# A change to a kernel

A Trainium2 kernel in raw Bass. Each change is traced through the code before it is run; then its result is given, and at the end why.

## The inputs

From the reference program:

~~~python
D_MODEL = 1024
BATCH = 1
SEQ = 256
DEPTH = 2
CTX_LEN = 256
GRID_W = 64
N_MIXERS = 4
Q_BLOCK = 128
ROPE_THETA = 10000.0
NORM_EPS = 1e-6
N_MOD = 9
D_FF = 2816
NEG_INF = -1e30
DA_QK_DIM = 64
DA_HEADS = D_MODEL // (2 * DA_QK_DIM)
DA_V_DIM = 2 * DA_QK_DIM
DA_QKV = 2 * DA_HEADS * 2 * DA_QK_DIM + DA_HEADS * DA_V_DIM
GA_HEAD_DIM = 128
GA_HEADS = D_MODEL // GA_HEAD_DIM
GA_KV_HEADS = 2
MLA_HEADS = 16
MLA_Q_RANK = 256
MLA_KV_RANK = 128
MLA_NOPE_DIM = 64
MLA_ROPE_DIM = 32
MLA_V_DIM = 64
SWA_HEAD_DIM = 64
SWA_HEADS = D_MODEL // SWA_HEAD_DIM
SWA_KV_HEADS = 2
WINDOW = 128
BAND = Q_BLOCK + 2 * WINDOW
ROPE_THETA_2 = 500000.0
ROPE_DIM = 16
DSA_HEADS = 8
DSA_HEAD_DIM = 64
DSA_NOPE_DIM = DSA_HEAD_DIM - ROPE_DIM
DSA_KV_RANK = 128
DSA_V_DIM = 64
IDX_HEADS = 4
IDX_DIM = 64
INDEX_TOPK = 256
SB_HEADS = 8
SB_HEAD_DIM = 64
ML_HEADS = 4
ML_HEAD_DIM = 128
ML_CHUNK = 64
ML_CONV = 4
N_BRANCHES = 3
BRANCH_WIDTH = 512
DSA_Q_WIDTH = DSA_HEADS * DSA_HEAD_DIM
def setup_inputs(seed=0):
    out = dict(first_inputs(seed))
    for name, value in second_inputs(seed + 1).items():
        if name != "x":
            out[name + "_2"] = value
    return out
def setup_inputs(seed=0):
    import zlib
    import numpy as np
    out = dict(_drawn_inputs(seed))
    spreads = {}
    factors = {'da_subln': 4.095,
     'ga_q_norm': 8.0,
     'ga_k_norm': 8.0,
     'dsa_kv_norm_w_2': 8.0,
     'ml_i_bias_2': 182.065,
     'ml_f_bias_2': 3.047,
     'ml_norm_w_2': 8.0,
     'norm_w_2': 4.714,
     'final_norm_w_2': 22.691}
    for name, (base, spread) in spreads.items():
        noise = np.random.default_rng([zlib.crc32(name.encode()), seed]).standard_normal(out[name].shape)
        drawn = base * np.exp(spread * noise) if base else spread * noise
        out[name] = __import__('jax').numpy.asarray(drawn.astype(out[name].dtype))
    for name, factor in factors.items():
        out[name] = (out[name] * factor).astype(out[name].dtype)
    return out
~~~

## The kernel

This version passes the check below. Parts that the changes do not touch are left out, as marked.

~~~python
from contextlib import ExitStack
import math
import numpy as np
import concourse.bass as bass
from concourse import mybir
F32 = mybir.dt.float32
F32R = mybir.dt.float32r
ACT = mybir.ActivationFunctionType
ALU = mybir.AluOpType
AX = mybir.AxisListType
P = 128
D = 1024
KC = D // P
S = 256
TT = 2 * S
DEPTH = 2
GRID_W = 64
N_MOD = 9
D_FF = 2816
FT = D_FF // P
EPS = 1e-6
DA_HEADS, DA_QK, DA_V = 8, 64, 128
LAMBDA_INIT = 0.8 - 0.6 * math.exp(-0.3 * 0)
GA_HEADS, GA_KV, GA_HD = 8, 2, 128
PARTS2 = dict(dsa_q=512, ckv=128, krope=16, idx_q=256, idx_k=64, idx_w=4, dsa_z=512, sb_q=512,
              sb_k=512, sb_v=512, sb_z=512, ml_qk=1024, ml_v=512, ml_i=4, ml_f=4, ml_o=512,
              ml_z=512, merge=3072)
ROPE = 16
DSA_HEADS, DSA_HD, DSA_R, DSA_NOPE = 8, 64, 128, 48
IDX_HEADS, TOPK = 4, 64
SB_HEADS, SB_HD = 8, 64
ML_HEADS, ML_HD, ML_TAPS = 4, 128, 4
BRANCHES, BW = 3, 512
NRING = 4
SLOT = 16 * P
HALF = 8 * P
NW = 3
NH = 3
ADA = 3 * KC // 2
NEG = -1e30
OUT_OF_REACH = -3.0e38
TAKEN = -3.4e38
FFN_SUBS = (0, 2, 3, 5)
ADA_AFTER = [[1] * 20 + [2] * 2, [1] * 20 + [2] * 2, [1] * 12 + [0] * 10, [0] * FT]
FFN_MODS = [2, 2, 1, 0]
OUT_BANK = [4, 6, 7, 0, 1, 2, 3, 5]
def slot_kinds():
    kinds = ["a"] * ADA
    def ffn(f):
        for j in range(FT):
            kinds.append("w")
            kinds.extend("a" * ADA_AFTER[f][j])
        kinds.extend("w" * (FT // 2))
    ffn(0)
    kinds.extend("w" * 16)
    ffn(1)
    ffn(2)
    kinds.extend("w" * 10)
    ffn(3)
    kinds.extend("w" * (47 * DEPTH))
    return kinds
KINDS = slot_kinds()
NSLOTS = len(KINDS)
HALF_SLOT = [n for n, k in enumerate(KINDS) if k == "w" for _ in range(2)]
# ... lines 65 to 70 stand in the diff
COL_AT = {}
_n = 0
for _name, _w in COLS.items():
    COL_AT[_name] = _n
    _n += _w
NCOLS = _n
TABS = dict(swap_pair=P, ident=P, ones=P)
HTABS = dict(swap_half=P, neg_tri=P, neg_ones=P, strict01=384, strictneg=384, incl01=384,
             causalneg=P, causalfar=P, sel=512)
TAB_AT = {}
for _tabs in (TABS, HTABS):
    _n = 0
    for _name, _w in _tabs.items():
        TAB_AT[_name] = _n
        _n += _w
NTABS, NHTABS = sum(TABS.values()), sum(HTABS.values())
T_READY_1 = 5 * 2 * 2 * KC + 2 * KC
T_READY_END = T_READY_1 + KC * (DEPTH + 1)
GATE_ROWS = dict(idx_w=0, ml_i=32, ml_f=64)
ACC_STEPS = 2 * KC - 1
SM_UNIT, SM_NLAM, SM_SUBG, SM_LAM, SM_GCOL, SM_TOP, SM_LN = 0, 60, 61, 62, 64, 80, 96
def program(nc, wk, x_in, cols_in, tabs_in, htabs_in, trig_in, uk_in, uv_in, out):
    with ExitStack() as ctx:
        def sem(name):
            return ctx.enter_context(nc.semaphore(name))
        top = nc.SBUF_PARTITION_SIZE_BYTES
        base = (nc.sbuf_base + 63) // 64 * 64
        at = {"fixed": base}
        def place(region, name, cols, dtype=F32):
            t = nc.alloc_sbuf_tensor_at(name, [P, cols], dtype, offset=at[region])
            at[region] += (cols * 4 + 31) // 32 * 32
            return t
        ring = place("fixed", "ring", NRING * SLOT)
        w_hi = place("fixed", "w_hi", NW * HALF, F32R)
        w_lo = place("fixed", "w_lo", NW * HALF, F32R)
        behind_h = at["fixed"] + KC * S * 4
        hT = place("fixed", "hT", KC * TT)
        cols = place("fixed", "cols", NCOLS + NCOLS % 2)
        tabs = place("fixed", "tabs", NTABS)
        htabs = place("fixed", "htabs", NHTABS)
        trig = place("fixed", "trig", 2 * S)
        cond = place("fixed", "cond", 2 * KC)
        modt = place("fixed", "modt", 6 * 48)
        modA = place("fixed", "modA", 6 * 16)
        modC = place("fixed", "modC", 6 * 16)
        small = place("fixed", "small", 256)
        rstd = place("fixed", "rstd", TT)
        phases = at["fixed"]
        at["first"] = phases
        u_hi = place("first", "u_hi", KC * TT, F32R)
        u_lo = place("first", "u_lo", KC * TT, F32R)
        uT = place("first", "uT", KC * TT)
        hr = place("first", "hr", 2 * TT)
        acc = hr
        at["mixer"] = at["ffn"] = at["first"]
        yT = place("mixer", "yT", KC * TT)
        sq = place("mixer", "sq", KC * TT)
        mix = place("mixer", "mix", 30 * S)
        hidden = place("ffn", "hidden", FT * TT)
        h_hi = place("ffn", "h_hi", NH * TT, F32R)
        h_lo = place("ffn", "h_lo", NH * TT, F32R)
        at["osq"] = phases + KC * TT * 4
        osq = place("osq", "osq", KC * TT)
        at["qk"] = at["first"]
        qk = place("qk", "qk", 16 * TT)
        at["second"] = phases
        uh2 = place("second", "uh2", KC * S, F32R)
        ul2 = place("second", "ul2", KC * S, F32R)
        conv = place("second", "conv", 8 * S)
        pad = place("second", "pad", 9 * S)
        ckv = place("second", "ckv", S)
        kr = place("second", "kr", S)
        ik = place("second", "ik", S)
        iq = place("second", "iq", 2 * S)
        sbq = place("second", "sbq", 4 * S)
        sbk = place("second", "sbk", 4 * S)
        sbv = place("second", "sbv", 4 * S)
        at["br_hi"] = at["second"]
        dq = place("second", "dq", 4 * S)
        qabs = place("second", "qabs", 8 * S)
# ... lines 151 to 172 left out
        assert at["behind_h"] <= behind_h + KC * S * 4
        assert max(at.values()) <= top, (max(at.values()), top)
# ... lines 175 to 180 left out
        whi_ready = sem("whi_ready")
        wlo_ready = sem("wlo_ready")
# ... lines 183 to 240 left out
        def ringed(slot, a, b):
            n = (slot % NRING) * SLOT
            return ring[:, n + a:n + b]
        def half_hi(h, a, b):
            n = (h % NW) * HALF
            return w_hi[:, n + a:n + b]
        def half_lo(h, a, b):
            n = (h % NW) * HALF
            return w_lo[:, n + a:n + b]
# ... lines 250 to 260 left out
        block = ctx.enter_context(nc.Block())
        @block.sync
        def _(sp):
            sp.dma_start(cols[:, 0:NCOLS], cols_in).then_inc(const_ready, 16)
            sp.dma_start(tabs[:, :], tabs_in).then_inc(const_ready, 16)
            sp.dma_start(hT[:, :], x_in).then_inc(const_ready, 16)
            n = 0
            def load(count):
                nonlocal n
                for _ in range(count):
                    if n >= NRING:
                        before = n - NRING
                        if KINDS[before] == "w":
                            sp.wait_ge(wlo_ready, 2 * NTH_OF_KIND[before])
                        else:
                            sp.wait_ge(acc_ready, NTH_OF_KIND[before])
                    sp.dma_start(ringed(n, 0, SLOT), wk[n * P:(n + 1) * P, :]).then_inc(w_ready[n % NRING], 16)
                    n += 1
            load(ADA)
            sp.dma_start(htabs[:, :], htabs_in).then_inc(htabs_ready, 16)
            sp.dma_start(trig[:, :], trig_in[0]).then_inc(trig_ready, 16)
            load(FT + 2 * ADA + FT // 2 + 16 + 4)
            sp.wait_ge(rope_ready, 16)
            sp.dma_start(trig[:, :], trig_in[1]).then_inc(trig_ready, 16)
            load(FT + 2 * ADA + FT // 2 - 4 + FT + ADA + FT // 2 + 10 + 4)
            sp.wait_ge(rope_ready, 26)
            sp.dma_start(trig[:, :], trig_in[2]).then_inc(trig_ready, 16)
            load(FT + FT // 2 - 4 + 8)
            for lay in range(DEPTH):
                if lay:
                    sp.wait_ge(b2["o_pair"], 12 * lay - 8)
                else:
                    sp.wait_ge(h_ready, 5 * 2 * KC + KC)
                sp.dma_start(wuk[:, :], uk_in[lay]).then_inc(uw_ready, 16)
                sp.dma_start(wuv[:, :], uv_in[lay]).then_inc(uw_ready, 16)
                load(47 if lay == 0 else 39)
            assert n == NSLOTS
            sp.wait_ge(t_ready, T_READY_END)
            sp.dma_start(out, uT[:, 0:KC * S]).then_inc(out_done, 16)
            sp.wait_ge(out_done, 16)
        @block.tensor
        def _(pe):
# ... lines 303 to 311 left out
            def weights(h):
                pe.wait_ge(wlo_ready, h + 1)
# ... lines 314 to 325 left out
            def column(bank, T, xh, xl, stride, ready=None, seen=0, per=1):
                nonlocal H
                for k in range(KC):
# ... lines 329 to 331 left out
                    last = three(bank[:, 0:T], half_hi(H, k * P, (k + 1) * P), half_lo(H, k * P, (k + 1) * P),
# ... lines 333 to 355 left out
            def ffn_in(T, f):
                tile = 0
                for j in range(FT):
# ... lines 359 to 366 left out
                    for _ in range(ADA_AFTER[f][j]):
                        ada_slot(tile)
                        tile += 2
            def ffn_out(T):
                nonlocal H, hids
                for j in range(FT):
# ... lines 373 to 376 left out
                    for m in range(KC):
# ... lines 378 to 385 left out
                        last = three(ps[OUT_BANK[m]][:, 0:T], half_hi(H, m * P, (m + 1) * P),
                                     half_lo(H, m * P, (m + 1) * P), h_h, h_l, j == 0, j == FT - 1)
# ... lines 388 to 396 left out
            def values(toks, xh=u_hi, xl=u_lo, stride=TT, after=None):
                nonlocal H, parts
                for t in range(toks):
# ... lines 400 to 402 left out
                    for k in range(KC):
# ... lines 404 to 407 left out
                        mm(bank, x_h, half_hi(h, n, n + 256), start=k == 0, stop=False)
                        mm(bank, x_l, half_hi(h, n, n + 256), start=False, stop=False)
                        last = mm(bank, x_h, half_lo(h, n, n + 256), start=False, stop=k == KC - 1)
# ... lines 411 to 559 left out
            for lay in range(DEPTH):
# ... lines 561 to 709 left out
                for g in range(BRANCHES):
                    for half in range(4):
# ... lines 712 to 714 left out
                        for t in range(2):
                            bank = bank_v()[:, 0:S]
                            for k in range(4):
                                last = three(bank, half_hi(H, (t * 4 + k) * P, (t * 4 + k + 1) * P),
                                             half_lo(H, (t * 4 + k) * P, (t * 4 + k + 1) * P),
# ... lines 720 to 730 left out
            assert H == HALVES
        @block.scalar
        def _(act):
            f = nc.scalar.activation
            H = K = a = v = parts = 0
# ... lines 736 to 746 left out
            def high():
                nonlocal K
                if K < HALVES:
                    n = HALF_SLOT[K]
                    act.wait_ge(w_ready[n % NRING], 16 * (n // NRING + 1))
                    f(half_hi(K, 0, HALF), ringed(n, K % 2 * HALF, (K % 2 + 1) * HALF), ACT.Copy).then_inc(whi_ready, 1)
                    K += 1
# ... lines 754 to 867 left out
            for sub in range(6):
# ... lines 869 to 871 left out
                if sub == 0:
                    for _ in range(NW):
# ... lines 874 to 943 left out
            for lay in range(DEPTH):
# ... lines 945 to 999 left out
                    act.wait_ge(b2["qabs"], 8 * lay + h + 1)
                    f(tile(qabs, h), bankA[a % 2][:, 0:S], ACT.Copy).then_inc(a_free, 1)
                    a += 1
                specs = []
                for h in range(DSA_HEADS):
                    for qt in range(2):
                        def spec(b, i, nk=P * (qt + 1)):
                            if i is None:
                                return ps[5 + b][:, 0:nk], tile(pt, b, 0, nk)
                            return tile(prob, b, 0, nk), tile(prob, b, 0, nk)
                        specs.append(spec)
                softmax_units(specs, 1, 1.0, lambda h, bank: f(tile(olat, h), bank[:, 0:S], ACT.Copy))
                def branch_high(j):
                    act.wait_ge(b2["br_ready"], 12 * lay + j + 1)
                    f(tile(br_hi, j), tile(zt, j), ACT.Copy).then_inc(b2["brhi_ready"], 1)
                for h in range(SB_HEADS + 1):
                    n = 8 * lay + h
                    if h < SB_HEADS:
                        act.wait_ge(b2["z_full"], n + 1)
                        if h >= 2:
                            act.wait_ge(b2["sp"], n - 1)
                        step(f(sx(h % 2, 1), ps[h % 2][:, 0:384], ACT.Abs))
                        step(f(sx(h % 2, 1), sx(h % 2, 1), ACT.Exp, scale=-1.0))
                        f(sx(h % 2, 1), sx(h % 2, 1), ACT.Ln, bias=col("one")).then_inc(b2["soft"], 1)
                    if h:
                        act.wait_ge(b2["lga"], n)
                        f(sx((h - 1) % 2, 2), sx((h - 1) % 2, 2), ACT.Exp).then_inc(b2["a_ready"], 1)
                    if 1 <= h <= 4:
                        branch_high(h - 1)
                act.wait_ge(b2["gcol_ready"], lay + 1)
                f(small[:, SM_LN + 40:SM_LN + 48], small[:, SM_GCOL + 8:SM_GCOL + 16], ACT.Exp,
                  scale=-1.0).then_inc(b2["mx"], 1)
                for h in range(ML_HEADS):
                    act.wait_ge(b2["mdist"], 4 * lay + h + 1)
                    f(sx(h % 2, 2), sx(h % 2, 0), ACT.Exp, scale=-1.0).then_inc(b2["mw"], 1)
                    branch_high(4 + h)
                act.wait_ge(b2["mln_var"], lay + 1)
                rms_inverse(small[:, SM_LN + 24:SM_LN + 32], small[:, SM_LN + 16:SM_LN + 24],
                            ML_HD).then_inc(b2["mln_rstd"], 1)
                for h in range(ML_HEADS):
                    branch_high(8 + h)
                for g in range(BRANCHES):
                    for half in range(4):
                        used()
                        if g == BRANCHES - 1:
                            for m in (2 * half, 2 * half + 1):
                                act.wait_ge(b2["mixed"], KC * lay + m + 1)
                                f(tile(uh2, m), tile(mixed, m), ACT.Copy).then_inc(b2["mixhi"], 1)
                v += 24
                parts += 12
                for m in range(KC):
                    used()
                v += KC
            squares(S, v_free, v - KC, 1, sq2, S)
            norm(S)
            assert H == K == HALVES
        @block.vector
        def _(dve):
            ts, tt, stt = nc.vector.tensor_scalar, nc.vector.tensor_tensor, nc.vector.scalar_tensor_tensor
            H = K = a = v = parts = 0
            steps = norms = mods = 0
            t_n = u_n = rots = hns = units = hids = 0
            adas = o_n = 0
            def mark(ins):
                nonlocal steps
                ins.then_inc(dve_step, 1)
                steps += 1
            def step(ins):
                mark(ins)
                dve.wait_ge(dve_step, steps)
            def modulation(sub, n):
                nonlocal mods
                lay, k = sub // 3, sub % 3
                m = modt[:, sub * 48:(sub + 1) * 48]
                step(tt(m, bankM[:, n:n + 48], col("ada_b", (lay * 72 + k * 24) * 2, 48), ALU.add))
                g = (lay * 6 + 2 * k) * 16
                mark(stt(modA[:, sub * 16:(sub + 1) * 16], m[:, 16:32], 1.0, col("norm_g", g, 16),
                         ALU.add, ALU.mult))
                stt(modC[:, sub * 16:(sub + 1) * 16], m[:, 32:48], 1.0 if k == 1 else 0.5,
                    col("norm_g", g + 16, 16), ALU.mult, ALU.mult).then_inc(mod_ready, 1)
# ... lines 1080 to 1086 stand in the diff
                    K += 1
            def pre(sub, T):
                nonlocal norms, t_n, u_n
                norms += 1
                dve.wait_ge(mod_ready, sub + 1)
                dve.wait_ge(rstd_ready, norms)
                def low_part(j):
                    c, s = divmod(j, T // S)
                    dve.wait_ge(u_ready, u_n + j + 1)
                    piece = slice(c * TT + s * S, c * TT + (s + 1) * S)
                    shift = modt[:, sub * 48 + 2 * c + s:sub * 48 + 2 * c + s + 1]
                    stt(u_lo[:, piece], uT[:, piece], shift, u_hi[:, piece].bitcast(F32),
                        ALU.add, ALU.subtract).then_inc(ulo_ready, 1)
                behind = 3
                pieces = KC * (T // S)
                for j in range(pieces):
                    c, s = divmod(j, T // S)
                    if j >= behind:
                        low_part(j - behind)
                    n = c * TT + s * S
                    k = sub * 16 + 2 * c + s
                    stt(uT[:, n:n + S], hT[:, n:n + S], modA[:, k:k + 1], rstd[:, s * S:(s + 1) * S],
                        ALU.mult, ALU.mult).then_inc(t_ready, 1)
                    t_n += 1
                    if sub == 0 and j in (2, 5, 8):
                        low()
                for j in range(pieces - behind, pieces):
                    low_part(j)
                u_n += pieces
            def post(sub, T):
                nonlocal norms, t_n
                norms += 1
                dve.wait_ge(rstd_ready, norms)
                pieces = [(c, s) for c in range(KC) for s in range(T // S)]
                behind = 2
                for j in range(len(pieces) + behind):
                    if j < len(pieces):
                        c, s = pieces[j]
                        n = c * TT + s * S
                        k = sub * 16 + 2 * c + s
                        stt(yT[:, n:n + S], yT[:, n:n + S], modC[:, k:k + 1], rstd[:, s * S:(s + 1) * S],
                            ALU.mult, ALU.mult).then_inc(t_ready, 1)
                    if j >= behind:
                        c, s = pieces[j - behind]
                        n = c * TT + s * S
                        to = c * S if sub == 5 else n
                        dve.wait_ge(t_ready, t_n + j - behind + 1)
                        if sub == 5:
                            dve.wait_ge(h_ready, 5 * 2 * KC + (c // 2 + 1 if c else 0))
                        tt(hT[:, to:to + S], hT[:, n:n + S], yT[:, n:n + S], ALU.add).then_inc(h_ready, 1)
                t_n += len(pieces)
            def ada_acc():
                nonlocal adas
                slot = ADA_SLOT[adas]
                if adas >= 2:
                    dve.wait_ge(ada_done, adas - 1)
                dve.wait_ge(w_ready[slot % NRING], 16 * (slot // NRING + 1))
                n = (adas % 2) * 4 * P
                for k in range(KC):
                    w = ringed(slot, 2 * k * P, 2 * (k + 1) * P)
                    for c in range(2):
                        to = acc[:, n + c * 2 * P:n + (c + 1) * 2 * P]
                        by = cond[:, 2 * k + c:2 * k + c + 1]
                        if k:
                            dve.wait_ge(acc_step, adas * ACC_STEPS + 2 * k + c - 1)
                        last = stt(to, w, by, to, ALU.mult, ALU.add) if k else ts(to, w, by, None, ALU.mult)
                        if (k, c) == (KC - 1, 1):
                            last.then_inc(acc_ready, 1)
                        else:
                            last.then_inc(acc_step, 1)
                adas += 1
            def ffn(T, nth):
                nonlocal H, a, v, hids
                def hidden_low(j):
                    nonlocal hids
                    b = hids % NH * TT
                    dve.wait_ge(hhi_ready, hids + 1)
                    tt(h_lo[:, b:b + T], hidden[:, j * T:(j + 1) * T], h_hi[:, b:b + T].bitcast(F32),
                       ALU.subtract).then_inc(hlo_ready, 1)
                    hids += 1
                for j in range(FT):
                    for _ in range(ADA_AFTER[nth][j]):
# ... lines 1169 to 1195 left out
            def lows(n):
                nonlocal H, a
                for _ in range(n):
# ... lines 1199 to 1256 left out
            stt(small[:, SM_NLAM:SM_NLAM + 1], small[:, SM_LAM + 1:SM_LAM + 2], LAMBDA_INIT,
                small[:, SM_LAM:SM_LAM + 1], ALU.subtract, ALU.subtract).then_inc(lam_ready, 1)
# ... lines 1259 to 1263 left out
            for sub in range(6):
# ... lines 1265 to 1268 left out
                elif sub == 1:
# ... lines 1270 to 1288 left out
                    def head_low(h):
# ... lines 1290 to 1293 left out
                        tt(u_lo[:, b], uT[:, b], u_hi[:, b].bitcast(F32), ALU.subtract).then_inc(olo_ready, 1)
# ... lines 1295 to 1302 left out
                else:
# ... lines 1304 to 1315 left out
                    specs = [(lambda b, i: ps[2 * b][:, :], None,
                              lambda b: [mix[:, GA_PROB + b * 512:GA_PROB + (b + 1) * 512]]) for _ in GA_UNITS]
                    softmax_units(specs, 1, GA_HD ** -0.5)
                    for h in range(GA_HEADS):
                        dve.wait_ge(o_free, DA_HEADS + h + 1)
                        b = slice(h * TT, h * TT + S)
                        tt(u_lo[:, b], uT[:, b], u_hi[:, b].bitcast(F32), ALU.subtract).then_inc(olo_ready, 1)
# ... lines 1323 to 1325 left out
            for lay in range(DEPTH):
# ... lines 1327 to 1334 left out
                for c in range(KC + behind):
# ... lines 1336 to 1339 left out
                    if c >= behind:
                        u_n += 1
                        dve.wait_ge(u_ready, u_n)
                        tt(tile(ul2, c - behind), tile(t2, c - behind), tile(uh2, c - behind).bitcast(F32),
                           ALU.subtract).then_inc(ulo_ready, 1)
# ... lines 1345 to 1366 left out
                step(stt(rows(6), rows(6), 0.0, rows(0), ALU.min, ALU.subtract))
                step(nc.vector.tensor_tensor_scan(rows(5), rows(7),
                                                  rows(6), 0.0, ALU.mult, ALU.add))
                step(tt(rows(2), rows(1), rows(5), ALU.subtract))
# ... lines 1371 to 1428 left out
                def branch_low(j):
                    dve.wait_ge(b2["brhi_ready"], 12 * lay + j + 1)
                    tt(tile(br_lo, j), tile(zt, j), tile(br_hi, j).bitcast(F32), ALU.subtract)\
# ... lines 1432 to 1458 left out
                def ml_dist(h):
# ... lines 1460 to 1464 left out
                    mark(ts(sx(h % 2, 0, 0, S), ps[2 + h % 2][:, 0:S], small[:, g:g + 1], 0.0, ALU.subtract, ALU.max))
                    ts(sx(h % 2, 0, S, P), ps[2 + h % 2][:, P:S], small[:, g + 4:g + 5], 0.0, ALU.subtract,
# ... lines 1467 to 1495 left out
                    ml_weigh(h)
                    if h + 1 < ML_HEADS:
                        ml_dist(h + 1)
                    ml_divide(h)
                    branch_low(4 + h)
                hb = sbq[:, :].rearrange("p (g e) -> p g e", e=P)
                wb = sbk[:, :].rearrange("p (g e) -> p g e", e=P)
                L = SM_LN
                dve.wait_ge(b2["mo_free"], 4 * lay + 4)
                step(nc.vector.tensor_reduce(small[:, L:L + 8], hb, AX.X, ALU.add))
                step(ts(small[:, L + 8:L + 16], small[:, L:L + 8], 1.0 / P, None, ALU.mult))
                for g in range(8):
                    mark(ts(sbq[:, g * P:(g + 1) * P], sbq[:, g * P:(g + 1) * P], small[:, L + 8 + g:L + 9 + g], None,
                            ALU.subtract))
                dve.wait_ge(dve_step, steps)
                step(tt(sbk[:, :], sbq[:, :], sbq[:, :], ALU.mult))
                nc.vector.tensor_reduce(small[:, L + 16:L + 24], wb, AX.X, ALU.add).then_inc(b2["mln_var"], 1)
                for j in range(4):
                    mark(tt(tile(zt, 8 + j), tile(zt, 8 + j), tile(zt, 12 + j), ALU.mult))
                dve.wait_ge(b2["mln_rstd"], lay + 1)
                for g in range(8):
                    last = ts(sbq[:, g * P:(g + 1) * P], sbq[:, g * P:(g + 1) * P], small[:, L + 24 + g:L + 25 + g], None,
                              ALU.mult)
                    if g < 7:
                        mark(last)
                last.then_inc(b2["mh_ready"], 1)
                dve.wait_ge(dve_step, steps)
                dve.wait_ge(b2["mt_done"], lay + 1)
                for h in range(ML_HEADS):
                    stt(tile(zt, 8 + h), ps[5 + h // 2][:, (h % 2) * S:(h % 2 + 1) * S],
                        col("mln", lay * 4 + h), tile(zt, 8 + h), ALU.mult, ALU.mult)\
                        .then_inc(b2["br_ready"], 1)
                for h in range(ML_HEADS):
                    branch_low(8 + h)
                def mixed_low(m):
                    dve.wait_ge(b2["mixhi"], KC * lay + m + 1)
                    tt(tile(ul2, m), tile(mixed, m), tile(uh2, m).bitcast(F32), ALU.subtract)\
                        .then_inc(b2["mixlo"], 1)
                for g in range(BRANCHES):
                    for m in range(KC):
                        if m % 2:
                            H += 1
                            dve.wait_ge(half_done, H)
                        else:
                            parts += 1
                            dve.wait_ge(part_done, parts)
                        gate = tile(merge, g * KC + m)
                        to = tile(mixed, m)
                        if g:
                            part = tile(tmp, m % 2)
                            tt(part, bankV[v % 2][:, 0:S], gate, ALU.mult).then_inc(v_free, 1)
                            v += 1
                            dve.wait_ge(v_free, v)
                            last = tt(to, to, part, ALU.add)
                            if g == BRANCHES - 1:
                                last.then_inc(b2["mixed"], 1)
                            else:
                                mark(last)
                        else:
                            tt(to, bankV[v % 2][:, 0:S], gate, ALU.mult).then_inc(v_free, 1)
                            v += 1
                        if m % 2:
                            low()
                        if g == BRANCHES - 1 and m >= 2:
                            mixed_low(m - 2)
                    dve.wait_ge(dve_step, steps)
                    dve.wait_ge(v_free, v)
                mixed_low(KC - 2)
                mixed_low(KC - 1)
                for m in range(KC):
                    H += 1
                    dve.wait_ge(half_done, H)
                    tt(tile(hT, m), bankV[v % 2][:, 0:S], tile(hT, m), ALU.add).then_inc(v_free, 1)
                    v += 1
                    low()
            norms += 1
            dve.wait_ge(rstd_ready, norms)
            dve.wait_ge(v_free, v)
            for c in range(KC):
                stt(uT[:, c * S:(c + 1) * S], tile(hT, c), col("final", c), rstd[:, 0:S],
# ... lines 1576 to 1582 stand in the diff
        self.n = 0
    def slot(self, *tiles):
        at = 0
        for w, c0, c1 in tiles:
            k, width = w.shape[0] // P, c1 - c0
            to = self.a[self.n, :, at:at + k * width].reshape(P, k, width)
            to[...] = w[:, c0:c1].reshape(k, P, width).transpose(1, 0, 2)
            at += k * width
        self.n += 1
    def tiles(self, w, c0, c1):
        for c in range(c0, c1, 2 * P):
            self.slot((w, c, c + P), (w, c + P, c + 2 * P))
    def values(self, w, c0, c1):
        for c in range(c0, c1, 2 * P):
            self.slot((w, c, c + 2 * P))
def pack_weights(z):
    wk = Stream()
    pending = []
    def ada(sub):
        lay, k = sub // 3, sub % 3
        return [(z["ada_w"][lay], c) for c in range(3 * k * D, 3 * (k + 1) * D, 2 * P)]
    def mod_slot():
        w, c = pending.pop(0)
        wk.slot((w, c, c + 2 * P))
    def ffn(f, mods):
        lay, half = divmod(f, 2)
        w_in, w_out = z["ffn_w_in"][lay, half], z["ffn_w_out"][lay, half]
        pending.extend(mods)
        for j in range(FT):
            wk.slot((w_in, j * P, (j + 1) * P), (w_in, D_FF + j * P, D_FF + (j + 1) * P))
            for _ in range(ADA_AFTER[f][j]):
                mod_slot()
        for k in range(0, FT, 2):
            wk.slot((w_out[k * P:(k + 1) * P], 0, D), (w_out[(k + 1) * P:(k + 2) * P], 0, D))
    pending.extend(ada(0))
    for _ in range(ADA):
        mod_slot()
    ffn(0, ada(1) + ada(2))
    w = z["da_w_in"][0]
    wk.tiles(w, 0, 2 * D)
    wk.values(w, 2 * D, 3 * D)
    wk.tiles(z["da_w_out"][0], 0, D)
    ffn(1, ada(3) + ada(4))
    ffn(2, ada(5))
    w = z["ga_w_in"][0]
    wk.tiles(w, 0, D + 2 * P)
    wk.values(w, D + 2 * P, D + 4 * P)
    wk.tiles(z["ga_w_out"][0], 0, D)
    ffn(3, [])
    at = dict(zip(PARTS2, np.cumsum([0] + list(PARTS2.values()))))
    for lay in range(DEPTH):
        w = z["w_in_2"][lay]
        def part(k):
            return w[:, at[k]:at[k] + PARTS2[k]]
        odd = np.zeros((D, 4 * P), np.float32)
        odd[:, 0:P] = part("ckv")
        for half in (0, 64):
            odd[:, P + half:P + half + ROPE] = part("krope")
            odd[:, 2 * P + half:2 * P + half + 64] = part("idx_k")
        for k, to in GATE_ROWS.items():
            odd[:, 3 * P + to:3 * P + to + 4] = part(k)
        wk.tiles(odd, 0, 4 * P)
        for k in ("idx_q", "dsa_q", "sb_q", "sb_k", "ml_qk"):
            wk.tiles(w, at[k], at[k] + PARTS2[k])
        wk.values(w, at["sb_v"], at["sb_v"] + 512)
        wk.values(w, at["ml_v"], at["ml_v"] + 512)
        for k in ("dsa_z", "sb_z", "ml_z", "ml_o", "merge"):
            wk.tiles(w, at[k], at[k] + PARTS2[k])
        for g in range(BRANCHES):
            b = z["w_branch_2"][lay, g]
            for c in range(0, D, 4 * P):
                wk.slot(*[(b, c + t * P, c + (t + 1) * P) for t in range(4)])
        wk.tiles(z["w_out_2"][lay], 0, D)
    assert wk.n == NSLOTS
    return wk.a.reshape(-1, SLOT)
def pack_columns(z):
    def chunks(v):
        return v.reshape(-1, P).T
    def twice(v):
        return np.repeat(chunks(v), 2, axis=1)
# ... lines 1663 to 1665 left out
    bias = np.zeros((P, DEPTH), np.float32)
# ... lines 1667 to 1673 left out
    assert all(parts[k].shape == (P, n) for k, n in COLS.items())
    return np.concatenate([parts[k] for k in COLS], 1)
def tables():
# ... lines 1677 to 1710 left out
    assert all(out[k].shape == (P, n) for t in (TABS, HTABS) for k, n in t.items())
    return [np.concatenate([out[k] for k in t], 1).astype(f) for t in (TABS, HTABS)] + [trig]
def kernel(**inputs):
# ... lines 1714 to 1719 left out
    uk = np.zeros((DEPTH, P, 4 * P), np.float32)
# ... lines 1721 to 1723 left out
    uv = z["w_dsa_uv_2"].reshape(DEPTH, P, DSA_HEADS * 64)
# ... lines 1725 to 1734 left out
~~~

## The check

Each version is built for the chip and then run in the instruction-level simulator with its race detector on. The run must end, and the outputs must be finite and agree with the reference within bounds. A version can fail by a data race, a semaphore race, a deadlock, NaN or inf, wrong values, a read of memory that it has not written, or a refusal by the build. The simulator fills memory that was never written with NaN and refuses most reads of bytes that still belong to an earlier tile.

## Change 1, to the kernel above

~~~diff
--- before.py
+++ after.py
@@ -65,6 +65,7 @@
 ADA_SLOT = [n for n, k in enumerate(KINDS) if k == "a"]
 NTH_OF_KIND = [KINDS[:n + 1].count(k) for n, k in enumerate(KINDS)]
 HALVES = len(HALF_SLOT)
+BLOCK2 = HALVES - 94 * DEPTH
 COLS = dict(cond=KC * 2, ada_b=DEPTH * 72 * 2, norm_g=DEPTH * 6 * KC * 2, lam=4, subln=1, gaq=1,
             gak=1, norm2=DEPTH * KC, final=KC, kvn=DEPTH, mln=DEPTH * 4, conv=DEPTH * ML_TAPS * 8,
             gate_bias=DEPTH, eps=1, one=1)
@@ -1080,7 +1081,7 @@
                 mods += 1
             def low():
                 nonlocal K
-                if K < HALVES:
+                if K < BLOCK2:
                     dve.wait_ge(whi_ready, K + 1)
                     tt(half_lo(K, 0, HALF), ringed(HALF_SLOT[K], K % 2 * HALF, (K % 2 + 1) * HALF),
                        half_hi(K, 0, HALF).bitcast(F32), ALU.subtract).then_inc(wlo_ready, 1)
@@ -1576,7 +1577,13 @@
                     ALU.mult, ALU.mult).then_inc(t_ready, 1)
                 t_n += 1
             assert t_n == T_READY_END
-            assert H == K == HALVES
+            assert H == HALVES and K == BLOCK2
+        @block.gpsimd
+        def _(pool):
+            for k in range(BLOCK2, HALVES):
+                pool.wait_ge(whi_ready, k + 1)
+                nc.gpsimd.tensor_tensor(half_lo(k, 0, HALF), ringed(HALF_SLOT[k], k % 2 * HALF, (k % 2 + 1) * HALF),
+                                        half_hi(k, 0, HALF).bitcast(F32), ALU.subtract).then_inc(wlo_ready, 1)
 class Stream:
     def __init__(self):
         self.a = np.empty((NSLOTS, P, SLOT), np.float32)
~~~

### Trace

1. The diff, hunk by hunk.
- Hunk 1 adds `BLOCK2 = HALVES - 94 * DEPTH`, a host constant.
- Hunk 2 bounds the vector engine's `low()` at `K < BLOCK2`. It touches `w_lo`, reads of `ring` and `w_hi`, the wait on `whi_ready` and the increment of `wlo_ready`.
- Hunk 3 changes the final assert and adds a GpSimd block that performs `low` for halves `BLOCK2..HALVES-1`. Each waits for `whi_ready >= k + 1` and increments `wlo_ready`.

2. The constant. `slot_kinds` ends with `"w" * (47 * DEPTH)`, and each "w" slot gives two halves: 94 per layer, 188 in all. BLOCK2 is therefore the first half of the second block. The 22 halves before it are the output weights of `ffn(3)`, since FT // 2 = 11 slots. Half BLOCK2-22+j belongs to output step j. The vector engine still calls `low()` in both layers, so K stops exactly at BLOCK2 and the assert holds.

3. Operand legality. `half_lo`, `ringed` and `half_hi(...).bitcast(F32)` are SBUF tiles of 128 x 1024 4-byte elements. The Trainium skill bars GpSimd from PSUM and lists TENSOR_TENSOR among its work. Shapes and dtypes equal those of the old vector instruction. No memory is added. Closed.

4. Is the ring data present when GpSimd reads it? The scalar engine's `high()` waits on `w_ready[n % NRING]`, then its copy increments `whi_ready`. GpSimd waits for that count, so both the DMA data and the high part are ordered before it. For the last half, `whi_ready >= HALVES` is reached, because the scalar block asserts K == HALVES. Closed.

5. Can GpSimd overwrite `w_lo` while TensorE reads it? Half k shares slot k % 3 with k-3. The scalar engine overwrites `w_hi` at the same index, after the release of half k-3 in `used()`, whose body is left out. The printed structure gives three initial highs under `for _ in range(NW)` and then one per consumed half. If `half_done` sits on the last of the `three` products, the `w_lo` reads are covered through `whi_ready`. GpSimd cannot go ahead of the scalar engine, so no separate fault appears here.

6. Does the ring refill respect GpSimd's read? Sync waits for `wlo_ready >= 2 * NTH_OF_KIND[before]`. In steady state in block 2 only GpSimd increments it, so the count covers both halves of the old slot. Consecutive GpSimd instructions do not read each other's output, so the skill's warning about Q7 cores does not bite: each completion joins all eight cores before the semaphore update.

7. At the handover, who can meet a count of `wlo_ready`? Write B for BLOCK2. The vector engine owes increments 1..B, and GpSimd adds B+1 onward. GpSimd's first instruction waits only for `whi_ready >= B + 1`. Question: does that imply `wlo_ready >= B` already?

8. Trace backward. `high(B)` runs when the slot of half B-3 is released: TensorE has finished half B-3, output step j = 19. That half required `pe.wait_ge(wlo_ready, h + 1)`, which is B-2. So the vector increments through B-2 are implied. Increments B-1 (half B-2) and B (half B-1) are not implied by this chain. `high(B-2)` and `high(B-1)` are finished, but `low(B-2)` and `low(B-1)` may still be queued or running on the vector engine.

9. Could another edge order them? The vector engine runs three lows up front and then one per finished half, so `low(B-1)` comes after half B-4 is released. TensorE's half B-3 also needs the hidden low part of step 19, but with NH = 3 its buffer permits it right after step 16, before `low(B-2)` and `low(B-1)`. The scalar lines of the feed-forward are left out, so a wait there cannot be excluded outright; nothing printed supplies one, and neither added line waits on `wlo_ready` or `dve_step`.

10. Follow the values. `wlo_ready` is B-2; the vector engine is late with `low(B-2)`. GpSimd finishes half B and makes it B-1. TensorE's wait for half B-2, `wlo_ready >= B-1`, passes although `w_lo` slot (B-2) % 3 still holds half B-5. Likewise the wait for B can be met by B-1 vector increments plus one from GpSimd. Sync's ring wait for the last `ffn(3)` slot, also value B, has the same weakness. In the old code all increments came from one in-order queue, so each count named one half.

11. Typical timing may hide it: the vector engine is normally ahead by two halves and values may come out right. Ordering by timing is still no ordering for the detector. Any data fault would be a consequence of the mistaken count, so the semaphore fault is met first. No cycle arises: all B + 188 increments are eventually made, and GpSimd waits only on the scalar engine.

12. Forecast: the new block's data accesses are otherwise covered, but the transfer of `wlo_ready` from the vector engine to GpSimd at half B lacks an edge. A semaphore race is expected. The remaining doubt is an unseen scalar-side wait on late vector work.

Verdict before the run: it fails with a semaphore race (chance of passing: 12 in 100).

### Result

The version failed with a semaphore race.

~~~text
SemaphoreRace: Pool (I-26283) increments semaphore 105:wlo_ready from 316 to 317 and is not ordered after PE (I-10535)'s wait for it >= 315, which can be met by DVE (I-24686) (incremented it to 315) and also by this update: on hardware the wait may pass after either.
~~~

## Trying a fix

Steps 8 and 10 found it: BLOCK2 is 316, so Pool's 316-to-317 update is half 316's, and PE's wait for 315 guards half 314. Pool must wait for DVE's last count, 316; one wait before its loop also covers the waits for 316.

~~~diff
--- before.py
+++ after.py
@@ -1581,4 +1581,5 @@
         @block.gpsimd
         def _(pool):
+            pool.wait_ge(wlo_ready, BLOCK2)
             for k in range(BLOCK2, HALVES):
                 pool.wait_ge(whi_ready, k + 1)
~~~

Every Pool increment now follows all 316 vector increments, so no count up to 316 can be met by Pool. The vector engine's first 316 lows need nothing from Pool, so no cycle is likely, and no memory is added. The remaining risk is a second fault: in block 2 the old vector lows also ordered TensorE and the scalar engine behind vector work, and some left-out line may have leaned on that. Chance of passing: 75 in 100.

The patched version passed the check.

The run confirms that the missing order was at the handover and that no second fault lay behind it for the check; the patched version was not run on a chip. The patch cures the fault and keeps GpSimd's share of the work. It gives up only the overlap of GpSimd's first subtractions with the vector engine's last ones. The same wait in the scalar engine's `high()`, ahead of half 316, would also supply the order, through `whi_ready`; it was not run, and whether it could close a cycle rests on left-out lines of the scalar and vector engines.

## Why change 1 failed

The rule is the message's: a wait must not be one that an unordered update can also meet. An increment that the wait did not count is safe once it is ordered after the wait, or after the increments that the wait counted. Before the change the vector engine alone made all increments, in order. A chip can be harmed if the vector engine is late: Sync's ring wait then passes early, and its load can overwrite ring data that `low(B-1)` has yet to read (not run).

The trace in hindsight. The forecast was right and the cause is the real one. Steps 7, 8 and 10 decided it, and they hold. Step 5 rested on the left-out body of `used()`, and step 9 on left-out feed-forward lines; the message settles step 9's doubt, since no unseen edge orders the pair. Step 10's weak ring wait follows from the same early increment; the patched version does not have it. The message names one wait of TensorE, so the ring wait was never shown failing by itself.

To carry over. When later increments of a counting semaphore move to another engine, check, for each wait on a count that the old engine makes, that the new engine's first increment is ordered after that wait or after the increments it counts, by working out which counts the new engine's existing waits really imply. Ordering it after the old engine's last increment, as the patch does, covers all these waits at once.
